# A change to a kernel

A Trainium2 kernel in raw Bass for eight cores. Each change is traced through the code before it is run; then its result is given, and at the end why.

## The inputs

From the reference program:

~~~python
D_MODEL = 1024
BATCH = 8
SEQ = 2048
DEPTH = 2
DEC_BATCH = 128
DEC_SEQ = 4
PAST_LEN = 16384
PAGE_SIZE = 128
N_MIXERS = 2
N_RET_LAYERS = (DEPTH + 1) // 2
N_SWA_LAYERS = DEPTH // 2
RET_HEADS = 4
RET_DK = 256
RET_DV = 512
RET_CHUNK = 128
SWA_Q_HEADS = 16
SWA_KV_HEADS = 4
SWA_GROUP = SWA_Q_HEADS // SWA_KV_HEADS
SWA_HEAD_DIM = 64
WINDOW = 128
SWA_BLOCK = 128
ROPE_THETA = 10000.0
D_FF = -(-8 * D_MODEL // (3 * 256)) * 256
EPS = 1e-6
kernel_name = "retnet_swa_sink_hybrid_step"
F32 = jnp.float32
def setup_inputs(seed: int = 0) -> dict:
    key = jax.random.key(seed)
    ks = jax.random.split(key, 16)
    nrm = lambda k, shape, scale: jax.random.normal(k, shape, F32) * scale
    ret_in_w = 2 * RET_HEADS * RET_DK + 2 * RET_HEADS * RET_DV
    swa_in_w = (SWA_Q_HEADS + 2 * SWA_KV_HEADS) * SWA_HEAD_DIM
    buf = min(WINDOW, PAST_LEN)
    return {
        "x_prompt": nrm(ks[0], (BATCH, SEQ, D_MODEL), 1.0),
        "x_sample": nrm(ks[1], (DEC_BATCH, DEC_SEQ, D_MODEL), 1.0),
        "state_ret": nrm(ks[2], (N_RET_LAYERS, DEC_BATCH, RET_HEADS, RET_DK, RET_DV), 0.3),
        "cache_swa_k": nrm(ks[3], (N_SWA_LAYERS, DEC_BATCH, buf, SWA_KV_HEADS, SWA_HEAD_DIM), 1.0),
        "cache_swa_v": nrm(ks[4], (N_SWA_LAYERS, DEC_BATCH, buf, SWA_KV_HEADS, SWA_HEAD_DIM), 1.0),
        "norm_mix": 1.0 + nrm(ks[5], (DEPTH, D_MODEL), 0.02),
        "norm_ffn": 1.0 + nrm(ks[6], (DEPTH, D_MODEL), 0.02),
        "w_ret_in": nrm(ks[7], (N_RET_LAYERS, D_MODEL, ret_in_w), D_MODEL ** -0.5),
        "w_ret_out": nrm(ks[8], (N_RET_LAYERS, RET_HEADS * RET_DV, D_MODEL), (RET_HEADS * RET_DV) ** -0.5),
        "w_swa_in": nrm(ks[9], (N_SWA_LAYERS, D_MODEL, swa_in_w), D_MODEL ** -0.5),
        "w_swa_out": nrm(ks[10], (N_SWA_LAYERS, SWA_Q_HEADS * SWA_HEAD_DIM, D_MODEL), (SWA_Q_HEADS * SWA_HEAD_DIM) ** -0.5),
        "swa_q_norm": 1.0 + nrm(ks[11], (N_SWA_LAYERS, SWA_HEAD_DIM), 0.02),
        "swa_k_norm": 1.0 + nrm(ks[12], (N_SWA_LAYERS, SWA_HEAD_DIM), 0.02),
        "swa_sinks": nrm(ks[13], (N_SWA_LAYERS, SWA_Q_HEADS), 1.0),
        "w_ffn_in": nrm(ks[14], (DEPTH, D_MODEL, 2 * D_FF), D_MODEL ** -0.5),
        "w_ffn_out": nrm(ks[15], (DEPTH, D_FF, D_MODEL), D_FF ** -0.5),
    }
~~~

## The kernel

This version passes the check below. Parts that the changes do not touch are left out, as marked.

~~~python
from contextlib import ExitStack
import itertools
import numpy as np
import concourse.bass as bass
import concourse.mybir as mybir
from concourse.bass_utils import run_bass_kernel_spmd
F32 = mybir.dt.float32
BF16 = mybir.dt.bfloat16
AF = mybir.ActivationFunctionType
ALU = mybir.AluOpType
AX = mybir.AxisListType
ENGS = ("pe", "act", "dve", "pool", "sp")
D = 1024
SEQ = 2048
NT = 16
NS = 64
NB = 16
TS = 4
PAST = 16384
RH, RDK, RDV = 4, 256, 512
QH, KVH, HD = 16, 4, 64
DFF = 2816
NU = DFF // 128
EPS = 1e-6
TOKS = SEQ + NS
LOOK = {"pe": 48, "act": 32, "dve": 32, "pool": 24, "sp": 24}
WINDOW = {"pe": 4000, "act": 4000, "dve": 4000, "pool": 4000, "sp": 1500}
LAT = {"pe": 0.28, "act": 0.12, "dve": 0.12, "pool": 0.15, "sp": 0.1}
SAME = {"pe": 0.0, "act": 0.06, "dve": 0.06, "pool": 0.1, "sp": 0.0}
TBL_PEN = 120
EPS_T = 0.05
RESERVE = 2
AHEAD = 12
DMA_RATE = 190e3
class Op:
    __slots__ = ("eng", "emit", "deps", "idx", "sig", "sigcnt", "slot", "cnt", "is_dma", "waits", "pre_slot_wait", "seq", "dur", "tbl", "reg", "vbs", "fin", "st",
                 "know", "prio", "nbytes")
    def __init__(self, eng, emit):
        self.eng = eng
        self.emit = emit
        self.deps = []
        self.idx = -1
        self.sig = False
        self.sigcnt = 0
        self.slot = None
# ... lines 46 to 70 left out
class PV:
# ... lines 72 to 79 left out
    def rearrange(self, pat, **kw):
        f = self.fn
        return PV(self.vb, lambda b: f(b).rearrange(pat, **kw))
    def unsqueeze(self, d):
        f = self.fn
        return PV(self.vb, lambda b: f(b).unsqueeze(d))
    def broadcast_to(self, shp):
        f = self.fn
        return PV(self.vb, lambda b: f(b).broadcast_to(shp))
# ... lines 89 to 92 left out
class Prog:
# ... lines 94 to 96 left out
        self.last_w = {}
        self.readers = {}
        self.slot_cnt = {}
        self.stack = ExitStack()
# ... lines 101 to 108 left out
    def sbuf(self, name, shape, dtype):
        return self.stack.enter_context(self.nc.sbuf_tensor(name, list(shape), dtype))
    def psum(self, name, shape, dtype):
        return self.stack.enter_context(self.nc.psum_tensor(name, list(shape), dtype))
# ... lines 113 to 115 left out
    def _first_touch(self, k, deps):
        n = self._name(k)
        ks = self.keys_of.setdefault(n, set())
# ... lines 119 to 132 left out
    def _track(self, op, reads, writes):
        deps = op.deps
# ... lines 135 to 153 left out
    def op(self, eng, emit, reads=(), writes=(), after=(), dur=0.3, tbl=None):
# ... lines 155 to 161 left out
        vs = {}
# ... lines 163 to 171 left out
    def dma(self, eng, out, in_, slot, reads=(), writes=(), new_gen=True, after=(), **kw):
        def emit(e, out=out, in_=in_, kw=kw):
            return e.dma_start(out=out, in_=in_, **kw)
        o = Op(eng, emit)
        o.is_dma = True
        self.nseq += 1
        o.seq = self.nseq
        o.prio = self.nseq + self.bias
        nb = 4
        for d_ in out.shape:
            nb *= d_
        o.nbytes = nb
        o.idx = len(self.ops[eng])
        self.ops[eng].append(o)
        o.deps.extend(after)
        c = self.slot_cnt.get(slot, 0)
        if new_gen:
            o.pre_slot_wait = c
        o.slot = slot
        o.cnt = c + 1
        self.slot_cnt[slot] = c + 1
        self._track(o, reads, writes)
        return o
# ... lines 195 to 221 left out
    def schedule(self):
# ... lines 223 to 228 left out
        for o in sorted(allops, key=lambda x: x.seq):
# ... lines 230 to 239 left out
            for d in ds.values():
                succ[id(d)].append((o, o.is_dma and d.is_dma and d in extra and d not in o.deps and o.pre_slot_wait == 0))
# ... lines 242 to 280 left out
        def decide(e):
# ... lines 282 to 294 left out
            for p, sq, i in few:
# ... lines 296 to 322 left out
                key = (q, k2, sq)
# ... lines 324 to 328 left out
        while done < total:
# ... lines 330 to 392 left out
            for s_, issue_only in succ[id(o)]:
                k = id(s_)
                tt = st + 0.1 if issue_only else (fin if s_.eng != e or o.is_dma else t_eng[e] + SAME[e])
# ... lines 396 to 407 left out
    def build(self, resched=True):
# ... lines 409 to 415 left out
        while moved:
            moved = False
            for e in ENGS:
                ops = self.ops[e]
                kn = known[e]
                while ptr[e] < len(ops):
# ... lines 422 to 445 left out
                    for k, v in sorted(need.items(), key=lambda kv: -(via[kv[0]].seq if kv[0] in via else 0)):
# ... lines 447 to 449 left out
                        o.waits.append((k, v))
                        if k[0] == "eng":
                            self.ops[k[1]][v].sig = True
                            src = self.ops[k[1]][v].know
                        else:
                            src = via[k].know if k in via else None
# ... lines 456 to 475 left out
        for e in ENGS:
            self.sems[e] = self.stack.enter_context(nc.semaphore("s_" + e))
        for s in self.slot_cnt:
            self.slot_sems[s] = self.stack.enter_context(nc.semaphore("d_" + str(s)))
# ... lines 480 to 516 left out
def build_consts():
# ... lines 518 to 531 left out
    qrow = np.zeros((RH, 128 + NS), np.float32)
    tt = np.tile(np.arange(TS, dtype=np.float32), NB)
# ... lines 534 to 537 left out
    kcol = np.zeros((128, 2 * RH), np.float32)
# ... lines 539 to 546 left out
    sdec = np.zeros((NS, RH, NS), np.float32)
# ... lines 548 to 571 left out
class Builder:
# ... lines 573 to 579 left out
        self.P = Prog(nc)
        self.din = {}
        self.dout = {}
        self.uid = 0
    def inp(self, name, shape):
        self.din[name] = self.nc.dram_tensor(name, list(shape), F32, kind="ExternalInput").ap()
        return self.din[name]
    def outp(self, name, shape):
        self.dout[name] = self.nc.dram_tensor(name, list(shape), F32, kind="ExternalOutput").ap()
        return self.dout[name]
    def init_mem(self, total_f32):
        self.R = self.P.sbuf("R", [128, total_f32], F32)
        self.R_total = total_f32 * 4
        self.live = {}
# ... lines 594 to 606 left out
        self.live[name] = (off, size)
# ... lines 608 to 641 left out
        for d_ in ap.shape[1:]:
            n *= d_
        return n
    def mm(self, out, lhsT, rhs, start, stop, reads, writes):
        return self.P.op("pe", lambda e: e.matmul(real(out), lhsT=lhsT, rhs=rhs, start=start, stop=stop), reads, writes,
                         dur=max(0.029, self._fsz(out) * 0.000422))
    def tr(self, out, in_, ident, reads, writes):
        return self.P.op("pe", lambda e: e.transpose(out=real(out), in_=in_, identity=ident), reads, writes, dur=0.06)
    _TBL = {"Silu": "silu", "Sqrt": "sqrt", "Exp": "exp", "Ln": "exp"}
    def act(self, out, in_, func, reads, writes, **kw):
        tbl = self._TBL.get(getattr(func, "name", str(func)).split(".")[-1])
        return self.P.op("act", lambda e: e.activation(out=real(out), in_=real(in_), func=func, **kw), reads, writes,
                         dur=(0.38 if "accum_out" in kw else 0.19) + self._fsz(out) * 0.000833, tbl=tbl)
    def _vd(self, out, eng):
        return 0.25 + self._fsz(out) * 0.0022 if eng == "pool" else 0.15 + self._fsz(out) * 0.00104
    def tt(self, out, in0, in1, op, reads, writes, eng="dve"):
        return self.P.op(eng, lambda e: e.tensor_tensor(out=out, in0=real(in0), in1=real(in1), op=op), reads, writes, dur=self._vd(out, eng))
    def ts(self, out, in0, s1, s2, op0, op1, reads, writes, eng="dve"):
# ... lines 660 to 664 left out
    def stt(self, out, in0, scalar, in1, op0, op1, reads, writes, eng="dve"):
        return self.P.op(eng, lambda e: e.scalar_tensor_tensor(out=out, in0=real(in0), scalar=scalar, in1=real(in1), op0=op0, op1=op1), reads, writes,
                         dur=self._vd(out, eng))
    def cp(self, out, in_, reads, writes, eng="dve"):
# ... lines 669 to 671 left out
    def memset(self, ap, val, writes, eng="dve"):
# ... lines 673 to 678 left out
    def bank(self, n=1, pin=False):
        vid = len(self.P.vb_of)
        vb = VBank(vid, n, pin)
        self.P.vb_of[vid] = vb
        return (vb, 0), [("ps", vid, j) for j in range(n)]
    def psf(self, i, n=1):
        vb, j = i
        PS = self.PS
        return PV(vb, lambda b: PS[:, b + j:b + j + n, :].rearrange("p a b -> p (a b)"))
    def psb(self, i):
        vb, j = i
        PS = self.PS
        return PV(vb, lambda b: PS[:, b + j, :].bitcast(BF16))
# ... lines 692 to 695 left out
class Mega(Builder):
    def plan_weights(self):
# ... lines 698 to 701 left out
        def rowpiece(name, w, r0, nchunk):
            pieces.append((name, [nchunk, D], w[r0:r0 + nchunk * 128, :].rearrange("(c p) n -> p c n", p=128)))
        wri, wro = d["w_ret_in"], d["w_ret_out"]
        only = self.only
        for h in range(RH if "ret" in only else 0):
            colpiece(f"rq{h}", wri, h * RDK, RDK)
            colpiece(f"rk{h}", wri, RH * RDK + h * RDK, RDK)
            colpiece(f"rv{h}", wri, 2 * RH * RDK + h * RDV, RDV)
            colpiece(f"rg{h}", wri, 2 * RH * RDK + RH * RDV + h * RDV, RDV)
            rowpiece(f"ro{h}", wro, h * RDV, RDV // 128)
        def ffn(l):
            wi, wo = d[f"w_ffn_in{l}"], d[f"w_ffn_out{l}"]
            u0 = 0
            for gi, G in enumerate(FFN_GROUPS):
                colpiece(f"fg{l}_{gi}", wi, u0 * 128, G * 128)
                colpiece(f"fu{l}_{gi}", wi, DFF + u0 * 128, G * 128)
                rowpiece(f"fo{l}_{gi}", wo, u0 * 128, G)
# ... lines 719 to 721 left out
        if "swa" in only:
            for j in range(3):
                colpiece(f"si{j}", d["w_swa_in"], j * 512, 512)
            rowpiece("so", d["w_swa_out"], 0, 8)
        if "ffn1" in only:
            ffn(1)
        self.W = {}
        self.wkey = {}
# ... lines 730 to 736 stand in the diff
                ptr = 0
            ev = [x for x in live if not (ptr + n <= x[0] or x[0] + x[1] <= ptr)]
            live = [x for x in live if x not in ev]
            live.append((ptr, n, name))
            v = self.WA[:, ptr:ptr + n].rearrange("p (a b) -> p a b", a=shp[0])
# ... lines 742 to 752 stand in the diff
            w = self.P.last_w.get(key)
            rs = self.P.readers.get(key, [])
            assert op.deps is not None
            op.deps.extend(rs)
            if w is not None:
                op.deps.append(w)
# ... lines 759 to 768 stand in the diff
        self.norm_ctx = {}
    def rsq(self, out, in_, n, keys):
        self.ts(in_, in_, EPS, None, ALU.add, None, keys, keys, eng="pool")
        self.tt(out, in_, self.mhalf[0:n, :].broadcast_to(list(in_.shape)), ALU.pow, keys + ["mhalf"], keys, eng="pool")
    def norm_tile(self, gi, t, part="ab"):
        n = 128 if t < NT else NS
        if "a" in part:
            i = self.norm_cnt % 2
            self.norm_cnt += 1
            self.norm_ctx[t] = i
            hb, hk = self.hbs[i], f"hb{i}"
            st = self.nst[:, i, :]
            sk = ("nst", i)
            xk = ("X", t)
            x = self.X[0:n, t, :]
            self.act(hb[0:n, :], x, AF.Square, [xk], [hk, sk], scale=D ** -0.5, accum_out=st[0:n, 0:1])
            self.rsq(st[0:n, 1:2], st[0:n, 0:1], n, [sk])
            self.act(hb[0:n, :], x, AF.Copy, [xk, sk], [hk], scale=st[0:n, 1:2])
        if "b" in part:
            i = self.norm_ctx.pop(t)
            hb, hk = self.hbs[i], f"hb{i}"
            bi, bk = self.bank()
            pb = self.psb(bi).rearrange("p (a b) -> p a b", a=8)
            for c in range(8):
                self.tr(pb[:, c, 0:n], hb[0:n, c * 128:(c + 1) * 128], self.ident[0:n, 0:n], [hk, "ident"], bk)
            self.tt(self.HT[:, :, t * 128:t * 128 + n], pb[:, :, 0:n], self.gainT[:, gi, :].unsqueeze(2).broadcast_to([128, 8, n]), ALU.mult,
                    bk + ["gainT"], [("HT", t)])
    def retention(self, next_norm):
        P = self.P
        lg = _ret_lg()
        g128 = [float(np.exp(np.float32(128.0) * lg[h])) for h in range(RH)]
        g4 = [float(np.exp(np.float32(4.0) * lg[h])) for h in range(RH)]
        A = self.alloc
        rcos, rsin = self.rcos, self.rsin
# ... lines 803 to 810 stand in the diff
        ta = A("ta", [512], F32); tb = A("tb", [512], F32)
        vc = [A(f"vc{i}", [512], BF16) for i in range(2)]; sg4 = A("sg4", [4, 512], BF16)
        sTm = [A(f"sTm{i}", [128], BF16) for i in range(2)]
        ktok = [A(f"ktok{i}", [256], BF16) for i in range(2)]
        gated = A("gated", [512], BF16); oTg = A("oTg", [4, 128], BF16)
        Sf = A("Sf", [2, 512], F32); Sb = A("Sb", [2, 512], BF16)
        rst = A("rst", [2, 4], F32)
        qr_s = A("qr_s", [2, NS], BF16); kr_s = A("kr_s", [2, NS], BF16); qd_s = A("qd_s", [2, NS], BF16)
        v_s = A("v_s", [512], BF16); sg_s = A("sg_s", [512], BF16); ktok_s = A("ktok_s", [256], BF16)
        sTm_s = A("sTm_s", [NS], BF16)
        qpad = [A(f"qpad{i}", [2, NS], BF16) for i in range(2)]
        kpad = [A(f"kpad{i}", [256], BF16) for i in range(2)]
        S0 = [A(f"S0_{i}", [2, 512], F32) for i in range(2)]
        S0b = A("S0b", [2, 512], BF16)
        for i in range(2):
            self.memset(qpad[i], 0.0, [f"qpad{i}"])
        HT, X, ident = self.HT, self.X, self.ident
        state, ss_out, sp_out = self.din["state"], self.dout["ss_out"], self.dout["sp_out"]
        gcnt = [0]
        pend_nb = []
        def rope(ps_i, keys, n, tok0, out, outkey, scale):
# ... lines 832 to 842 stand in the diff
            w = self.W[wname]
            for oc in range(2):
                for dc in range(8):
                    self.mm(self.psf((bi[0], bi[1] + oc))[:, 0:n], w[:, dc, oc * 128:(oc + 1) * 128], HT[:, dc, tok0:tok0 + n],
                            dc == 0, dc == 7, [self.wkey[wname]] + htkeys, [bk[oc]])
            return bi, bk
        def proj_tm(wname, n, tok0, htkeys):
            bi, bk = self.bank(1)
            w = self.W[wname]
            for dc in range(8):
                self.mm(self.psf(bi)[0:n, :], HT[:, dc, tok0:tok0 + n], w[:, dc, :], dc == 0, dc == 7,
                        [self.wkey[wname]] + htkeys, bk)
            return bi, bk
        def gn_elem(n, o_bank, o_keys, sgbuf, sgkey):
            i = gcnt[0] % 2
            gcnt[0] += 1
            r_ = rst[:, i, :]; rk = ("rst", i)
            self.act(gated[0:n, :], self.psf(o_bank)[0:n, :], AF.Square, o_keys, ["gated", rk], scale=RDV ** -0.5, accum_out=r_[0:n, 0:1])
            self.rsq(r_[0:n, 2:3], r_[0:n, 0:1], n, [rk])
            self.stt(gated[0:n, :], self.psf(o_bank)[0:n, :], r_[0:n, 2:3], sgbuf[0:n, :], ALU.mult, ALU.mult,
                     o_keys + [rk, sgkey], ["gated"])
        def gn_tr(n):
            ti, tk = self.bank()
            pb = self.psb(ti).rearrange("p (a b) -> p a b", a=8)
            for ec in range(4):
                self.tr(pb[:, ec, 0:n], gated[0:n, ec * 128:(ec + 1) * 128], ident[0:n, 0:n], ["gated", "ident"], tk)
            self.act(oTg[:, :, 0:n], pb[:, 0:4, 0:n], AF.Copy, tk, ["oTg"])
        def gn_out(h, n, xt):
            yi, yk = self.bank(2)
            wo = self.W[f"ro{h}"]
            for hf in range(2):
                for ec in range(4):
                    self.mm(self.psf((yi[0], yi[1] + hf))[0:n, :], oTg[:, ec, 0:n], wo[:, ec, hf * 512:(hf + 1) * 512], ec == 0, ec == 3,
                            ["oTg", self.wkey[f"ro{h}"]], [yk[hf]])
            xv = X[0:n, xt, :]
            self.tt(xv, xv, self.psf(yi, 2)[0:n, :], ALU.add, [("X", xt)] + yk, [("X", xt)])
            if h == RH - 1 and "nonext" not in self.dbg:
                if n == 128:
                    next_norm(xt, "a")
                    pend_nb.append(xt)
                else:
                    next_norm(xt)
        for h in range(RH):
            P.dma("sp", decT, c["c_decT"][:, h, :], slot="c2", writes=["decT"])
# ... lines 887 to 920 stand in the diff
            for s in range(4):
                tok0 = s * 512
                htk = [("HT", 4 * s + i) for i in range(4)]
                qb = qr[s % 2]; kb = kr[s % 2]; qbk = f"qr{s % 2}"; kbk = f"kr{s % 2}"
                bi, bk = proj_fm(f"rq{h}", 512, tok0, htk)
                rope(bi, bk, 512, tok0, qb, qbk, 1.0)
                bi, bk = proj_fm(f"rk{h}", 512, tok0, htk)
                rope(bi, bk, 512, tok0, kb, kbk, 1.0 / 16.0)
# ... lines 929 to 934 stand in the diff
                    t0 = cidx * 128
                    hk1 = [("HT", cidx)]
                    i2 = cidx % 2
                    qdb = qd[i2]; qdk = f"qd{i2}"
                    stb = sTm[i2]; stk = f"sTm{i2}"
                    ktb = ktok[i2]; ktk = f"ktok{i2}"
                    vcb = vc[i2]; vck = f"vc{i2}"
# ... lines 942 to 944 left out
                    s0k = f"S0_{r}"; qpk = f"qpad{r}"; kpk = f"kpad{r}"
                    ti, tk = self.bank()
                    pb = self.psb(ti).rearrange("p (a b) -> p a b", a=8)
                    for hf in range(2):
                        self.tr(pb[:, hf, :], kb[:, hf, c0:c0 + 128], ident, [kbk, "ident"], tk)
                    self.act(ktb, pb[:, 0:2, :].rearrange("p a b -> p (a b)"), AF.Copy, tk + ["kcol"], [ktk], scale=kcol[:, h:h + 1])
                    self.act(S0b.rearrange("p a b -> p (a b)"), S0[r].rearrange("p a b -> p (a b)"), AF.Copy, [s0k], ["S0b"])
                    self.cp(qpad[r][:, :, 4 * b:4 * b + 4], qd_s[:, :, 4 * b:4 * b + 4], ["qd_s"], [qpk])
                    self.ts(kpad[r][0:NS, :], ktok_s[0:NS, :], rowmask[0:NS, b:b + 1], None, ALU.mult, None, ["ktok_s", "rowmask"], [kpk])
                    bi, bk = proj_tm(f"rv{h}", 128, t0, hk1)
                    self.act(vcb, self.psf(bi), AF.Copy, bk, [vck])
                    ui, uk = self.bank(2)
                    for hf in range(2):
                        self.mm(self.psf((ui[0], ui[1] + hf)), ktb[:, hf * 128:(hf + 1) * 128], vcb, True, True, [ktk, vck], [uk[hf]])
                    Sfv = Sf.rearrange("p a b -> p (a b)")
                    self.stt(Sfv, Sfv, g128[h], self.psf(ui, 2), ALU.mult, ALU.add, ["Sf"] + uk, ["Sf"])
# ... lines 961 to 974 left out
                    si, sk_ = self.bank()
# ... lines 976 to 1010 left out
    def ffn(self, l, last, next_norm=None):
        P = self.P
        A = self.alloc
# ... lines 1014 to 1018 left out
        HT, X = self.HT, self.X
        tiles = [(s * 512, 512, [("HT", 4 * s + i) for i in range(4)]) for s in range(4)] + [(SEQ, NS, [("HT", NT)])]
        ng = len(FFN_GROUPS)
        uidx = 0
        for gi, G in enumerate(FFN_GROUPS):
            wg, wu, wo = self.W[f"fg{l}_{gi}"], self.W[f"fu{l}_{gi}"], self.W[f"fo{l}_{gi}"]
            kg, ku, ko = self.wkey[f"fg{l}_{gi}"], self.wkey[f"fu{l}_{gi}"], self.wkey[f"fo{l}_{gi}"]
            for si, (tok0, n, htk) in enumerate(tiles):
                ab = aT[si % 2]; abk = f"aT{t}{si % 2}"
                for u in range(G):
                    sb = sgl[uidx % 2]; sbk = f"sgl{t}{uidx % 2}"
                    uidx += 1
                    g2_, gk2 = self.bank(2)
                    gi_, gk = g2_, gk2[0:1]
                    ui_, uk = (g2_[0], 1), gk2[1:2]
                    for dc in range(8):
                        self.mm(self.psf(gi_)[:, 0:n], wg[:, dc, u * 128:(u + 1) * 128], HT[:, dc, tok0:tok0 + n], dc == 0, dc == 7,
                                [kg] + htk, gk)
                    for dc in range(8):
                        self.mm(self.psf(ui_)[:, 0:n], wu[:, dc, u * 128:(u + 1) * 128], HT[:, dc, tok0:tok0 + n], dc == 0, dc == 7,
                                [ku] + htk, uk)
                    self.act(sb[:, 0:n], self.psf(gi_)[:, 0:n], AF.Silu, gk, [sbk])
                    self.tt(ab[:, u, 0:n], sb[:, 0:n], self.psf(ui_)[:, 0:n], ALU.mult, [sbk] + uk, [(abk, u)])
                pend_norm = []
                for tt_ in range((n + 127) // 128):
                    m = min(128, n - tt_ * 128)
                    xt = (tok0 // 128 + tt_) if tok0 < SEQ else NT
                    yi, yk = self.bank(2)
                    for hf in range(2):
                        for u in range(G):
# ... lines 1049 to 1055 stand in the diff
                        if xt < NT:
                            P.dma("sp", self.dout["yp"][xt * 128:(xt + 1) * 128, :], xv, slot="yo", reads=[("X", xt)], new_gen=False)
                        else:
# ... lines 1059 to 1064 stand in the diff
        c = self.din
        scos = A("scos", [NT + 1, 32], F32); ssin = A("ssin", [NT + 1, 32], F32)
        gq = A("gq", [2, 64], F32)
        esink = A("esink", [16], F32); esinkp = A("esinkp", [16], F32)
        ones = A("ones", [128], BF16)
        P.dma("sp", scos, c["c_scos"][:, :, :], slot="c0", writes=["scos"])
        P.dma("sp", ssin, c["c_ssin"][:, :, :], slot="c1", writes=["ssin"])
        P.dma("sp", gq[:, 0, :], c["swa_q_norm"][0:1, :].partition_broadcast(128), slot="c5", writes=[("gq", 0)])
        P.dma("sp", gq[:, 1, :], c["swa_k_norm"][0:1, :].partition_broadcast(128), slot="c8", writes=[("gq", 1)])
        P.dma("sp", esink, c["swa_sinks"][0:1, :].partition_broadcast(128), slot="c6", writes=["esink"])
        for hk_ in range(4):
            for hf in range(2):
                for g_ in range(2):
                    hd = 4 * hk_ + 2 * g_ + hf
                    col = hk_ * 4 + hf * 2 + g_
                    P.dma("sp", esinkp[:, col:col + 1], c["swa_sinks"][0:1, hd:hd + 1].partition_broadcast(128), slot="c7",
                          writes=[("esinkp", col)], new_gen=False)
        self.memset(ones, 1.0, ["ones"])
        self.swa_c = (scos, ssin, gq, esink, esinkp, ones)
    def swa(self, next_norm):
        P = self.P
        A = self.alloc
        c = self.din
        HT, X, ident = self.HT, self.X, self.ident
        scos, ssin, gq, esink, esinkp, ones = self.swa_c
        band, cmask, nmask = self.band, self.cmask, self.nmask
# ... lines 1091 to 1109 left out
        wso, kso = self.W["so"], self.wkey["so"]
# ... lines 1111 to 1160 left out
        def front_tr(n_, fr):
# ... lines 1162 to 1166 left out
            ti, tk = self.bank()
            pb = self.psb(ti).rearrange("p (a b) -> p a b", a=8)
# ... lines 1169 to 1171 left out
            ti, tk = self.bank()
            pb = self.psb(ti).rearrange("p (a b) -> p a b", a=8)
# ... lines 1174 to 1176 left out
        def scores(n_, hk_):
# ... lines 1178 to 1182 left out
            si, sk_ = self.bank(2)
# ... lines 1184 to 1189 left out
            src = self.psf(si, 2).rearrange("p (h x) -> p h x", h=2)[:, :, 0:w_].rearrange("p h (k x) -> p h k x", k=nkb)
# ... lines 1191 to 1221 left out
        def o_tr(n_):
            ti, tk = self.bank()
            pb = self.psb(ti).rearrange("p (a b) -> p a b", a=8)
            for cc in range(8):
                self.tr(pb[:, cc, :], o_n[:, 2 * cc:2 * cc + 2, :].rearrange("p a b -> p (a b)"), ident, [("o_n", cc // 4), "ident"], tk)
            self.act(oT, pb, AF.Copy, tk, ["oT"])
        def o_mm(n_):
            yi, yk = self.bank(2)
            for hf in range(2):
                for cc in range(8):
                    self.mm(self.psf((yi[0], hf)), oT[:, cc, :], wso[:, cc, hf * 512:(hf + 1) * 512], cc == 0, cc == 7, ["oT", kso], [yk[hf]])
            xv = X[:, n_, :]
            self.tt(xv, xv, self.psf(yi, 2), ALU.add, [("X", n_)] + yk, [("X", n_)])
            next_norm(n_, "a")
        for n_ in range(nblk):
            if n_ == 0:
                front_tr(0, front(128, 0, [("HT", 0)], 0, mk_vdst(0), False))
            fr = None
            for pr in range(2):
                scores(n_, 2 * pr)
                scores(n_, 2 * pr + 1)
                if pr == 0 and n_ + 1 < nblk:
                    fr = front(128, (n_ + 1) * 128, [("HT", n_ + 1)], n_ + 1, mk_vdst(n_ + 1), n_ + 1 == NT - 1)
                pvmm(n_, 2 * pr)
                pvmm(n_, 2 * pr + 1)
            if fr is not None:
                front_tr(n_ + 1, fr)
            o_tr(n_)
            o_mm(n_)
# ... lines 1251 to 1258 stand in the diff
        pn = A("pn", [16, NS], BF16)
        kc = [A(f"kc{i}", [256], F32) for i in range(2)]; vcc = [A(f"vcc{i}", [256], F32) for i in range(2)]
        kcd = A("kcd", [4, 2, 64], BF16); vcd = [A(f"vcd{i}", [4, 2, 64], BF16) for i in range(2)]
        kTc = A("kTc", [4, 128], BF16); pc = [A(f"pc{i}", [16, TS], BF16) for i in range(2)]
        def vdst_s(ps, bk):
            self.act(vfs[0:NS, :], ps[0:NS, 256:512], AF.Copy, bk, ["vfs"])
            self.act(vdn[0:NS], ps[0:NS, 256:512].rearrange("p (a b) -> p a b", a=4).unsqueeze(2).broadcast_to([NS, 4, 2, 64]), AF.Copy,
                     bk, ["vdn"])
        q_r, qrk, kdup, kdk = front(NS, SEQ, [("HT", NT)], NT, vdst_s, True)
        self.free("qa", "qb_", "sq", "tabs0", "tabs1", "sst")
        dsb = A("dsb", [16, NS], F32); o_sn = A("o_sn", [16, NS], BF16)
        for b in range(NB):
            P.dma("sp", ks_out[b, 124:128, :], kf[4 * b:4 * b + 4, :], slot="kso2", reads=["kf"], new_gen=False)
            P.dma("sp", vs_out[b, 124:128, :], vfs[4 * b:4 * b + 4, :], slot="vso2", reads=["vfs"], new_gen=False)
        ti, tk = self.bank()
        pb = self.psb(ti).rearrange("p (a b) -> p a b", a=8)
        for cc in range(8):
            self.tr(pb[:, cc, 0:NS], q_r[0:NS, 2 * cc:2 * cc + 2, :].rearrange("p a b -> p (a b)"), ident[0:NS, 0:NS], [qrk, "ident"], tk)
        self.act(qT_s, pb[:, :, 0:NS], AF.Copy, tk, ["qT_s"])
        ti, tk = self.bank()
        pb = self.psb(ti).rearrange("p (a b) -> p a b", a=8)
        for hk_ in range(4):
            self.tr(pb[:, hk_, 0:NS], kdup[0:NS, hk_, :, :].rearrange("p a b -> p (a b)"), ident[0:NS, 0:NS], [kdk, "ident"], tk)
        self.act(kTd_s, pb[:, 0:4, 0:NS], AF.Copy, tk, ["kTd_s"])
        si, sk_ = self.bank(2)
        for hf in range(2):
# ... lines 1285 to 1308 left out
        for b in range(NB):
# ... lines 1310 to 1317 left out
            ti, tk = self.bank()
            pb = self.psb(ti).rearrange("p (a b) -> p a b", a=8)
# ... lines 1320 to 1322 left out
            si, sk_ = self.bank(2)
# ... lines 1324 to 1328 left out
            pc4 = pcb.rearrange("p (k h g) t -> p k h (g t)", k=4, h=2)
            for hf in range(2):
                self.act(pc4[:, :, hf, :], self.psf((si[0], si[1] + hf))[:, 0:32].rearrange("p (k x) -> p k x", k=4), AF.Exp, [sk_[hf]], [pck],
                         scale=HD ** -0.5)
# ... lines 1333 to 1346 left out
        for hk_ in range(4):
            sl = slice(hk_ * 256, (hk_ + 1) * 256)
            self.tt(o_sn[:, 4 * hk_:4 * hk_ + 4, :].rearrange("p x (b t) -> p b x t", t=TS),
                    oacc[:, sl].rearrange("p (b x t) -> p b x t", x=4, t=TS), dsf[:, sl].rearrange("p (b x t) -> p b x t", x=4, t=TS),
                    ALU.mult, [ok_[hk_ // 2], "dsb"], ["o_sn"])
        xv = X[0:NS, NT, :]
        for hf2 in range(2):
            yi, yk = self.bank(2)
            for hf in range(2):
                idx = 0
                for hk_ in range(4):
                    for g_ in range(2):
                        cch = 2 * hk_ + g_
                        lh = o_sn[hf * 64:(hf + 1) * 64, hk_ * 4 + hf * 2 + g_, :]
                        self.mm(self.psf((yi[0], yi[1] + hf))[0:NS, :], lh, wso[hf * 64:(hf + 1) * 64, cch, hf2 * 512:(hf2 + 1) * 512],
                                idx == 0, idx == 7, ["o_sn", kso], [yk[hf]])
                        idx += 1
            xh = xv[:, hf2 * 512:(hf2 + 1) * 512]
            for hf in range(2):
                self.tt(xh, xh, self.psf((yi[0], yi[1] + hf))[0:NS, :], ALU.add, [("X", NT), yk[hf]], [("X", NT)])
        next_norm(NT)
        self.free("scos", "ssin", "gq", "esink", "esinkp", "ones",
                  "q_r0", "kdup0", "kdup1", "kf",
                  "vfs", "vdn", "qT_s", "kTd_s", "pn", "kc0", "kc1", "vcc0", "vcc1", "kcd", "vcd0", "vcd1", "kTc", "pc0", "pc1",
                  "dsb", "o_sn")
    def build(self, consts):
# ... lines 1373 to 1379 stand in the diff
        for k, v in consts.items():
            inp(k, v.shape)
        outp("yp", [SEQ, D]); outp("ys", [NS, D]); outp("sp_out", [RH, RDK, RDV]); outp("ss_out", [NB, RH, RDK, RDV])
        outp("kp", [128, 256]); outp("vp", [128, 256]); outp("ks", [NB, 128, 256]); outp("vs", [NB, 128, 256])
        st = self.stage
        if isinstance(st, (set, frozenset, tuple, list)):
            self.only = set(st)
# ... lines 1387 to 1390 left out
        self.X = self.alloc("Xbuf", [NT + 1, D], F32)
        self.HT = self.alloc("HTbuf", [8, TOKS], BF16)
        self.WA = self.alloc("WAbuf", [W_ELEMS], BF16)
        self.ident = self.alloc("ident", [128], BF16)
        self.mhalf = self.alloc("mhalf", [1], F32)
        self.memset(self.mhalf, -0.5, ["mhalf"])
        P.dma("pool", self.ident, self.din["c_ident"][:, :], slot="cid", writes=["ident"])
        self.band = self.alloc("band", [2, 128], BF16)
        self.cmask = self.alloc("cmask", [TS], BF16)
# ... lines 1400 to 1419 stand in the diff
            self.retention(nn(1))
        else:
            self.free("rcos", "rsin")
            for t in allt:
                self.norm_tile(1, t)
        if "dumpx" in self.dbg:
            for t in range(NT):
                P.dma("sp", self.dout["yp"][t * 128:(t + 1) * 128, :], self.X[:, t, :], slot="yo", reads=[("X", t)], new_gen=False)
# ... lines 1428 to 1431 left out
        else:
            for t in allt:
                self.norm_tile(2, t)
        if "swa" in only:
            self.swa(nn(3))
        else:
            for t in allt:
                self.norm_tile(3, t)
# ... lines 1440 to 1449 left out
        m = Mega(stage=stage)
        nc = m.build(consts)
        _CACHE[stage] = (nc, consts)
    return _CACHE[stage]
def kernel(x_prompt, x_sample, state_ret, cache_swa_k, cache_swa_v, norm_mix, norm_ffn,
           w_ret_in, w_ret_out, w_swa_in, w_swa_out, swa_q_norm, swa_k_norm, swa_sinks,
           w_ffn_in, w_ffn_out, _stage=99):
# ... lines 1457 to 1463 stand in the diff
    }
    shared.update(consts)
    in_maps = []
    for c in range(8):
        m = dict(shared)
        m["xp"] = f(x_prompt[c])
        m["xs"] = f(x_sample[NB * c:NB * (c + 1)]).reshape(NS, D)
        m["state"] = f(state_ret[0, NB * c:NB * (c + 1)])
        m["ck"] = f(cache_swa_k[0, NB * c:NB * (c + 1)]).reshape(NB, 128, 256)
        m["cv"] = f(cache_swa_v[0, NB * c:NB * (c + 1)]).reshape(NB, 128, 256)
        in_maps.append(m)
    res = run_bass_kernel_spmd(nc, in_maps, core_ids=list(range(8)))
    rs = res.results
    y_p = np.stack([r["yp"] for r in rs], 0).astype(np.float32)
    y_s = np.concatenate([r["ys"].reshape(NB, TS, D) for r in rs], 0).astype(np.float32)
    st_p = np.stack([r["sp_out"] for r in rs], 0)[None].astype(np.float32)
    st_s = np.concatenate([r["ss_out"] for r in rs], 0)[None].astype(np.float32)
    k_p = np.stack([r["kp"].reshape(128, KVH, HD) for r in rs], 0)[None].astype(np.float32)
    v_p = np.stack([r["vp"].reshape(128, KVH, HD) for r in rs], 0)[None].astype(np.float32)
    k_s = np.concatenate([r["ks"].reshape(NB, 128, KVH, HD) for r in rs], 0)[None].astype(np.float32)
    v_s = np.concatenate([r["vs"].reshape(NB, 128, KVH, HD) for r in rs], 0)[None].astype(np.float32)
    return (y_p, y_s, st_p, st_s, k_p, v_p, k_s, v_s)
~~~

## The check

Each version is built for the chip and then run in the instruction-level simulator with its race detector on. The run must end, and the outputs must be finite and agree with the reference within bounds. A version can fail by a data race, a semaphore race, a deadlock, NaN or inf, wrong values, a read of memory that it has not written, or a refusal by the build. The simulator fills memory that was never written with NaN and refuses most reads of bytes that still belong to an earlier tile.

## Change 1, to the kernel above

~~~diff
--- before.py
+++ after.py
@@ -730,7 +730,8 @@
         live = []
         ptr = 0
         self.evictions = []
-        prev_w = None
+        prev_w = []
+        self.wop = {}
         for i, (name, shp, src) in enumerate(pieces):
             n = int(np.prod(shp))
             if ptr + n > W_ELEMS:
@@ -742,11 +743,32 @@
             self.W[name] = v
             key = ("W", name)
             self.wkey[name] = key
-            op = self.P.dma("pool", v, src, slot=("w", i % 8), writes=[key], after=([prev_w] if prev_w is not None else []))
-            prev_w = op
+            op = self.P.dma("pool", v, src, slot=("w", i % 8), writes=[key], after=prev_w[-2:-1])
+            prev_w.append(op)
+            self.wop[name] = op
+            if i == 1:
+                self.load_rope(0)
+            elif i == 3:
+                self.load_rope(4, prev_w[2:3])
+            elif i == 4:
+                self.load_rope(1, prev_w[3:4])
+            elif i == 5:
+                self.load_rope(2, prev_w[4:5])
+                self.load_rope(3, prev_w[4:5])
+            elif i == 7:
+                self.load_late(prev_w[6:7])
             for x in ev:
                 self.evictions.append((op, x[2]))
             ptr += n
+    def load_rope(self, s, after=()):
+        a, n = s * 512, 512 if s < 4 else NS
+        for buf, nm in ((self.rcos, "rcos"), (self.rsin, "rsin")):
+            self.P.dma("pool", buf[:, a:a + n], self.din["c_" + nm][:, a:a + n], slot=("pc", nm, s), writes=[(nm, s)], after=after)
+    def load_late(self, after):
+        d = self.din
+        self.P.dma("pool", self.band, d["c_band"][:, :, :], slot="pc2", writes=["band"], after=after)
+        self.P.dma("pool", self.cmask, d["c_cmask"][:, :], slot="pc3", writes=["cmask"], after=after)
+        self.P.dma("pool", self.nmask[0:NS], d["c_nmask"][:, :], slot="pc4", writes=["nmask"], after=after)
     def resolve_evictions(self):
         for op, name in self.evictions:
             key = ("W", name)
@@ -759,10 +781,7 @@
     def norm_setup(self):
         P = self.P
         self.gainT = self.alloc("gainT", [4, 8], F32)
-        srcs = [("norm_mix", 0), ("norm_ffn", 0), ("norm_mix", 1), ("norm_ffn", 1)]
-        for i, (nm, l) in enumerate(srcs):
-            P.dma("sp", self.gainT[:, i, :], self.din[nm][l:l + 1, :].rearrange("o (c p) -> p (o c)", p=128), slot="gT",
-                  writes=["gainT"], new_gen=False, allow_slow_non_contiguous=True)
+        P.dma("sp", self.gainT, self.din["norms"][:, :, :], slot="gT", writes=["gainT"])
         self.hbs = [self.alloc(f"hb{i}", [D], BF16) for i in range(2)]
         self.nst = self.alloc("nst", [2, 4], F32)
         self.norm_cnt = 0
@@ -803,8 +822,6 @@
         decT = A("decT", [128], F32); qrow = A("qrow", [128 + NS], F32); kcol = A("kcol", [2 * RH], F32)
         sdec = A("sdec", [NS], F32); rowmask = A("rowmask", [NB], F32)
         c = self.din
-        P.dma("sp", kcol, c["c_kcol"][:, :], slot="c4", writes=["kcol"])
-        P.dma("sp", rowmask[0:NS], c["c_rowmask"][:, :], slot="c6", writes=["rowmask"])
         qr = [A(f"qr{i}", [2, 512], BF16) for i in range(2)]
         kr = [A(f"kr{i}", [2, 512], BF16) for i in range(2)]
         qd = [A(f"qd{i}", [2, 128], BF16) for i in range(2)]
@@ -832,11 +849,11 @@
             x1 = self.psf(ps_i)[:, 0:n]; x2 = self.psf((ps_i[0], ps_i[1] + 1))[:, 0:n]
             cs = rcos[:, tok0:tok0 + n]; sn = rsin[:, tok0:tok0 + n]
             a = ta[:, 0:n]; b_ = tb[:, 0:n]
-            self.stt(a, x1, scale, cs, ALU.mult, ALU.mult, [keys[0], "rcos"], ["ta"])
-            self.stt(b_, x2, scale, sn, ALU.mult, ALU.mult, [keys[1], "rsin"], ["tb"])
+            self.stt(a, x1, scale, cs, ALU.mult, ALU.mult, [keys[0], ("rcos", tok0 // 512)], ["ta"])
+            self.stt(b_, x2, scale, sn, ALU.mult, ALU.mult, [keys[1], ("rsin", tok0 // 512)], ["tb"])
             self.tt(out[:, 0, 0:n], a, b_, ALU.subtract, ["ta", "tb"], [outkey])
-            self.stt(a, x2, scale, cs, ALU.mult, ALU.mult, [keys[1], "rcos"], ["ta"])
-            self.stt(b_, x1, scale, sn, ALU.mult, ALU.mult, [keys[0], "rsin"], ["tb"])
+            self.stt(a, x2, scale, cs, ALU.mult, ALU.mult, [keys[1], ("rcos", tok0 // 512)], ["ta"])
+            self.stt(b_, x1, scale, sn, ALU.mult, ALU.mult, [keys[0], ("rsin", tok0 // 512)], ["tb"])
             self.tt(out[:, 1, 0:n], a, b_, ALU.add, ["ta", "tb"], [outkey])
         def proj_fm(wname, n, tok0, htkeys):
             bi, bk = self.bank(2)
@@ -887,34 +904,44 @@
             P.dma("sp", qrow, c["c_qrow"][:, h, :], slot="c3", writes=["qrow"])
             P.dma("sp", sdec[0:NS], c["c_sdec"][:, h, :], slot="c5", writes=["sdec"])
             if h == 0:
-                self.norm_tile(0, NT)
+                P.dma("sp", kcol, c["c_kcol"][:, :], slot="c4", writes=["kcol"])
+                P.dma("sp", rowmask[0:NS], c["c_rowmask"][:, :], slot="c6", writes=["rowmask"])
+                self.load_x(NT, after=[self.wop["rv0"]])
+                for t in range(4, 8):
+                    self.load_x(t, after=[self.wop["rv0"]])
                 for t in range(NT if "normup" in self.dbg else 4):
                     self.norm_tile(0, t)
-            st_keys = [("HT", NT)]
-            bi, bk = proj_fm(f"rq{h}", NS, SEQ, st_keys)
-            rope(bi, bk, NS, SEQ, qr_s, "qr_s", 1.0)
-            bi, bk = proj_fm(f"rk{h}", NS, SEQ, st_keys)
-            rope(bi, bk, NS, SEQ, kr_s, "kr_s", 1.0 / 16.0)
-            self.tt(qd_s, qr_s, qrow[:, 128:128 + NS].unsqueeze(1).broadcast_to([128, 2, NS]), ALU.mult, ["qr_s", "qrow"], ["qd_s"])
-            bi, bk = proj_tm(f"rv{h}", NS, SEQ, st_keys)
-            self.act(v_s[0:NS, :], self.psf(bi)[0:NS, :], AF.Copy, bk, ["v_s"])
-            bi, bk = proj_tm(f"rg{h}", NS, SEQ, st_keys)
-            self.act(sg_s[0:NS, :], self.psf(bi)[0:NS, :], AF.Silu, bk, ["sg_s"])
-            ti, tk = self.bank()
-            pb = self.psb(ti).rearrange("p (a b) -> p a b", a=8)
-            for hf in range(2):
-                self.tr(pb[0:NS, hf, :], kr_s[:, hf, :], ident, ["kr_s", "ident"], tk)
-            self.act(ktok_s[0:NS, :], pb[0:NS, 0:2, :].rearrange("p a b -> p (a b)"), AF.Copy, tk + ["kcol"], ["ktok_s"],
-                     scale=kcol[0:NS, RH + h:RH + h + 1])
-            si, sk_ = self.bank()
-            for hf in range(2):
-                self.mm(self.psf(si)[0:NS, 0:NS], kr_s[:, hf, :], qr_s[:, hf, :], hf == 0, hf == 1, ["kr_s", "qr_s"], sk_)
-            self.tt(sTm_s[0:NS, :], self.psf(si)[0:NS, 0:NS], sdec[0:NS, :], ALU.mult, sk_ + ["sdec"], ["sTm_s"])
-            osi, osk = self.bank(1, True)
-            self.mm(self.psf(osi)[0:NS, :], sTm_s[0:NS, :], v_s[0:NS, :], True, False, ["sTm_s", "v_s"], osk)
+                self.norm_tile(0, NT)
+            def sample_pre():
+                st_keys = [("HT", NT)]
+                bi, bk = proj_fm(f"rq{h}", NS, SEQ, st_keys)
+                rope(bi, bk, NS, SEQ, qr_s, "qr_s", 1.0)
+                bi, bk = proj_fm(f"rk{h}", NS, SEQ, st_keys)
+                rope(bi, bk, NS, SEQ, kr_s, "kr_s", 1.0 / 16.0)
+                self.tt(qd_s, qr_s, qrow[:, 128:128 + NS].unsqueeze(1).broadcast_to([128, 2, NS]), ALU.mult, ["qr_s", "qrow"], ["qd_s"])
+                bi, bk = proj_tm(f"rv{h}", NS, SEQ, st_keys)
+                self.act(v_s[0:NS, :], self.psf(bi)[0:NS, :], AF.Copy, bk, ["v_s"])
+                bi, bk = proj_tm(f"rg{h}", NS, SEQ, st_keys)
+                self.act(sg_s[0:NS, :], self.psf(bi)[0:NS, :], AF.Silu, bk, ["sg_s"])
+                ti, tk = self.bank()
+                pb = self.psb(ti).rearrange("p (a b) -> p a b", a=8)
+                for hf in range(2):
+                    self.tr(pb[0:NS, hf, :], kr_s[:, hf, :], ident, ["kr_s", "ident"], tk)
+                self.act(ktok_s[0:NS, :], pb[0:NS, 0:2, :].rearrange("p a b -> p (a b)"), AF.Copy, tk + ["kcol"], ["ktok_s"],
+                         scale=kcol[0:NS, RH + h:RH + h + 1])
+                si, sk_ = self.bank()
+                for hf in range(2):
+                    self.mm(self.psf(si)[0:NS, 0:NS], kr_s[:, hf, :], qr_s[:, hf, :], hf == 0, hf == 1, ["kr_s", "qr_s"], sk_)
+                self.tt(sTm_s[0:NS, :], self.psf(si)[0:NS, 0:NS], sdec[0:NS, :], ALU.mult, sk_ + ["sdec"], ["sTm_s"])
+                osi, osk = self.bank(1, True)
+                self.mm(self.psf(osi)[0:NS, :], sTm_s[0:NS, :], v_s[0:NS, :], True, False, ["sTm_s", "v_s"], osk)
+                return osi, osk
             for b in range(2):
                 P.dma("sp", S0[b % 2], state[b, h].rearrange("(c p) e -> p c e", p=128), slot=("s0", b % 2),
-                      writes=[f"S0_{b % 2}"])
+                      writes=[f"S0_{b % 2}"], after=[self.wop["rv0"]])
+            if h == 0:
+                for t in range(8, NT):
+                    self.load_x(t, after=[self.wop["rg0" if t < 12 else "ro0"]])
             self.memset(Sf, 0.0, ["Sf"])
             self.memset(Sb, 0.0, ["Sb"])
             prev = None
@@ -929,6 +956,8 @@
                 for cc in range(4):
                     bi, bk = proj_tm(f"rg{h}", 128, tok0 + cc * 128, [("HT", 4 * s + cc)])
                     self.act(sg4[:, cc, :], self.psf(bi), AF.Silu, bk, [("sg4", cc)])
+                if s == 0:
+                    osi, osk = sample_pre()
                 for cc in range(4):
                     cidx = s * 4 + cc
                     c0 = cc * 128
@@ -1049,7 +1078,7 @@
                             self.mm(self.psf((yi[0], yi[1] + hf))[0:m, :], ab[:, u, tt_ * 128:tt_ * 128 + m], wo[:, u, hf * 512:(hf + 1) * 512],
                                     u == 0, u == G - 1, [(abk, u), ko], [yk[hf]])
                     xv = X[0:m, xt, :]
-                    self.tt(xv, xv, self.psf(yi, 2)[0:m, :], ALU.add, [("X", xt)] + yk, [("X", xt)])
+                    self.mark = self.tt(xv, xv, self.psf(yi, 2)[0:m, :], ALU.add, [("X", xt)] + yk, [("X", xt)])
                     if next_norm is not None and gi == ng - 1:
                         pend_norm.append(xt)
                     if last and gi == ng - 1:
@@ -1059,6 +1088,9 @@
                             P.dma("sp", self.dout["ys"][:, :], xv, slot="yo", reads=[("X", xt)], new_gen=False)
                 for xt in pend_norm:
                     next_norm(xt)
+            if l == 0 and gi == 0:
+                P.dma("sp", self.dout["ks"][:, 0:124, :], self.din["ck"][:, 4:128, :], slot="kso", after=[self.mark])
+                P.dma("sp", self.dout["vs"][:, 0:124, :], self.din["cv"][:, 4:128, :], slot="vso", after=[self.mark])
     def swa_consts(self):
         P = self.P
         A = self.alloc
@@ -1251,8 +1283,6 @@
             next_norm(n_, "b")
         ck, cv = c["ck"], c["cv"]
         ks_out, vs_out = self.dout["ks"], self.dout["vs"]
-        P.dma("sp", ks_out[:, 0:124, :], ck[:, 4:128, :], slot="kso")
-        P.dma("sp", vs_out[:, 0:124, :], cv[:, 4:128, :], slot="vso")
         self.free("vf", "vaug0", "vaug1", "vaug2", "qT0", "qT1", "kTd0", "kTd1", "kTd2", "pT0", "pT1", "o_n", "oT", "dn")
         vfs = A("vfs", [256], F32); vdn = A("vdn", [4, 2, 64], BF16)
         qT_s = A("qT_s", [8, NS], BF16); kTd_s = A("kTd_s", [4, NS], BF16)
@@ -1373,7 +1403,7 @@
         P = self.P
         inp, outp = self.inp, self.outp
         inp("xp", [SEQ, D]); inp("xs", [NS, D]); inp("state", [NB, RH, RDK, RDV]); inp("ck", [NB, 128, 256]); inp("cv", [NB, 128, 256])
-        inp("norm_mix", [2, D]); inp("norm_ffn", [2, D])
+        inp("norms", [128, 4, 8])
         inp("w_ret_in", [D, 6144]); inp("w_ret_out", [2048, D]); inp("w_swa_in", [D, 1536]); inp("w_swa_out", [D, D])
         inp("swa_q_norm", [1, 64]); inp("swa_k_norm", [1, 64]); inp("swa_sinks", [1, 16])
         inp("w_ffn_in0", [D, 2 * DFF]); inp("w_ffn_in1", [D, 2 * DFF]); inp("w_ffn_out0", [DFF, D]); inp("w_ffn_out1", [DFF, D])
@@ -1400,20 +1430,18 @@
         self.nmask = self.alloc("nmask", [NS], BF16)
         self.rcos = self.alloc("rcos", [TOKS], BF16)
         self.rsin = self.alloc("rsin", [TOKS], BF16)
-        cdin = self.din
-        P.dma("pool", self.rcos, cdin["c_rcos"][:, :], slot="pc0", writes=["rcos"])
-        P.dma("pool", self.rsin, cdin["c_rsin"][:, :], slot="pc1", writes=["rsin"])
-        P.dma("pool", self.band, cdin["c_band"][:, :, :], slot="pc2", writes=["band"])
-        P.dma("pool", self.cmask, cdin["c_cmask"][:, :], slot="pc3", writes=["cmask"])
-        P.dma("pool", self.nmask[0:NS], cdin["c_nmask"][:, :], slot="pc4", writes=["nmask"])
-        P.dma("sp", self.X[0:NS, NT, :], self.din["xs"][:, :], slot=("x", NT), writes=[("X", NT)])
-        xl = []
-        for t in range(NT):
-            xl.append(P.dma("sp", self.X[:, t, :], self.din["xp"][t * 128:(t + 1) * 128, :], slot=("x", t), writes=[("X", t)],
-                            after=([xl[t - 4]] if t >= 4 else [])))
+        self.norm_setup()
+        xl = [None] * (NT + 1)
+        def load_x(t, after=()):
+            if t < NT:
+                xl[t] = P.dma("sp", self.X[:, t, :], self.din["xp"][t * 128:(t + 1) * 128, :], slot=("x", t), writes=[("X", t)], after=after)
+            else:
+                xl[t] = P.dma("sp", self.X[0:NS, NT, :], self.din["xs"][:, :], slot=("x", NT), writes=[("X", NT)], after=after)
+        self.load_x = load_x
+        for t in range(4):
+            load_x(t)
         self.plan_weights()
         only = self.only
-        self.norm_setup()
         nn = lambda gi, le=False: (lambda t, part="ab": self.norm_tile(gi, t, part))
         allt = list(range(NT)) + [NT]
         if "ret" in only:
@@ -1457,7 +1485,7 @@
     nc, consts = _get_program(_stage)
     f = lambda a: np.ascontiguousarray(np.asarray(a, dtype=np.float32))
     shared = {
-        "norm_mix": f(norm_mix), "norm_ffn": f(norm_ffn),
+        "norms": f(np.stack([norm_mix[0], norm_ffn[0], norm_mix[1], norm_ffn[1]], 0).reshape(4, 8, 128).transpose(2, 0, 1)),
         "w_ret_in": f(w_ret_in[0]), "w_ret_out": f(w_ret_out[0]), "w_swa_in": f(w_swa_in[0]), "w_swa_out": f(w_swa_out[0]),
         "swa_q_norm": f(swa_q_norm), "swa_k_norm": f(swa_k_norm), "swa_sinks": f(swa_sinks),
         "w_ffn_in0": f(w_ffn_in[0]), "w_ffn_in1": f(w_ffn_in[1]), "w_ffn_out0": f(w_ffn_out[0]), "w_ffn_out1": f(w_ffn_out[1]),
~~~

### Trace

1. The diff, in order.
- `plan_weights`: `prev_w` becomes a list; weight DMA i waits on `prev_w[-2:-1]` instead of on DMA i-1; `self.wop` is filled; `load_rope` and `load_late` are issued after pieces 1, 3, 4, 5 and 7.
- `load_rope`: ten DMAs with keys `(nm, s)` and slots `("pc", nm, s)`. `load_late`: `band`, `cmask`, `nmask`.
- `norm_setup`: one `gainT` DMA from the new input `norms`.
- `retention`: `kcol` and `rowmask` loads move; `rope` reads keyed slices; X loads are spread out with `after`; the sample part becomes `sample_pre`, called at s == 0; S0 loads get an `after`.
- `ffn`/`swa`: `self.mark`; the `kso`/`vso` copies move into ffn 0.
- `build`/`kernel`: `norms` [128,4,8]; `norm_setup` moves up; `load_x`.

2. `gainT`. The host stacks four rows, reshapes to (4,8,128) and transposes to (128,4,8), so element [p,i,c] is `norm_i[c*128+p]`. The old pattern `"o (c p) -> p (o c)"` gave the same element, and the row order mix0, ffn0, mix1, ffn1 is unchanged. One DMA writes the whole [128,4,8] tile, and `norm_tile` reads it under the key `"gainT"`. Values agree.

3. Rope slices. Is every slice written before it is read? `rope` is called with tok0 = 0, 512, 1024, 1536 and SEQ = 2048, so tok0 // 512 is 0, 1, 2, 3, 4. `load_rope(s)` covers 512 columns from s*512, and s = 4 covers 64 from 2048. All five are issued in `plan_weights`, ahead of `retention`. The fp32-to-bf16 cast stays on the pool queue, where the Trainium skill's DMA page puts casts. The `after` slices hold one existing op each: at i = 3 `prev_w[2:3]` is rv0, at i = 5 `prev_w[4:5]` is ro0, at i = 7 `prev_w[6:7]` is rk1. Semaphore slots grow by eight.

4. X loads. Tiles 0 to 3 load in `build`, and `norm_tile(0, 0..3)` reads them. Tile NT and tiles 4 to 7 load in the h == 0 block, NT before `self.norm_tile(0, NT)`. Tiles 8 to 15 load before the s loop. The norms of tiles 4 to 15 lie in lines left out; HT from s = 1 on needs them, and the printed block before the s loop norms only tiles 0 to 3 and NT, so they fall after the loads. `rv0`, `rg0` and `ro0` are pieces 2, 3 and 4, and each chains back to the first pieces through i-2. No cycle is formed.

5. `sample_pre`. Does the chunk loop see its results? It runs at s == 0 before `for cc in range(4)` of the chunks, and returns `osi, osk` to the enclosing scope. `qd_s`, `ktok_s`, `sTm_s`, `v_s` and `sg_s` are tracked by key. `kcol` and `rowmask` are loaded in the h == 0 block before their first printed reads. The pinned bank is taken later than before, and its open accumulation starts with `True, False` as before. Bank choice itself lies in lines left out.

6. Cache copies. `ks[:, 0:124]` and the later `ks_out[b, 124:128]` do not overlap, and the sources are inputs. `self.mark` takes the return of `tt`, which returns `self.P.op(...)`; the end of `op` is left out, though every helper returns its value. Slots `kso` and `vso` are used once each.

7. Weight slots. With two chains in flight, could two DMAs share a semaphore? Slot `("w", i % 8)` has new generations with `pre_slot_wait = c`, so DMA i waits for DMA i-8. Pieces i and i+1 use different slots. That part is ordered.

8. Weight bytes. What protects the readers of an evicted piece? The lines are `live = [x for x in live if x not in ev]` and `self.evictions.append((op, x[2]))`. A piece x leaves `live` as soon as one new piece A touches any part of it, and only A receives x's readers in `resolve_evictions`. If the next piece B lands in the rest of x, x is no longer in `live`, and B gets no dependency on x's readers. Formerly B waited on A through `after=[prev_w]`, and A waited on x's readers, which covered it.

9. Now B = i+1 waits on `prev_w[-2:-1]`, that is piece i-1, and not on A = i. Can B fit wholly inside x, so that no later victim protects it? Sizes per partition: rq and rk hold 8*256 = 2048 elements each, rv, rg and ro 4096 each. Successive rq_h and rk_h together fill one 4096 piece unless the ring lines them up with an older rq/rk pair. `W_ELEMS` is left out. Two trial sizes:
- 20480: rq2 takes [12288,14336) and evicts ro0 at [12288,16384); rk2 takes [14336,16384), evicts nothing, and waits only on ro1, which waited on rg0's readers. ro0 is read by `gn_out` after those.
- 24576: rk2 takes the second half of rg0 and waits on ro1, which waited on rv0's readers; those normally come after rg0's on the PE queue, so this trial may stay ordered.

10. The FFN has the same shape. NU = 22, and each of fg, fu, fo holds G*1024 elements; `FFN_GROUPS` is left out. With groups of 4 and a last group of 2, in the 24576 ring, fg0_5 lands on the first half of fg0_3 and fu0_5 on the second. fu0_5 then waits on fo0_4, which waited only on fo0_2's readers, while group 3 still reads fg0_3. A ring of 32768 would align the retention pieces, but X at 69632 bytes, HT at 33792 and 65536 for WA come to 168960, leaving about 43 KiB of the roughly 208 KiB usable, which the retention buffers plus rope tables overrun.

11. Does the pool queue close it? Both DMAs are issued there, and the Trainium skill's DMA page says a semaphore wait is done by the issuing sequencer before dispatch. If A stands ahead of B in that queue, B is issued after A's waits and is safe. But `schedule` orders ops by readiness and priority, and no printed edge ties B behind A. While A waits for x's readers, B becomes ready once piece i-1 has landed, and may go first. The choosing lines are left out, so this order is likely and not proved.

12. Correction to step 7: slot order closes only the semaphore; it does not order B's write against x's readers on the PE.

13. Weighing. The norms, rope slices, X loads, sample block and cache copies hold. The remaining fault is the lost A-to-B edge: a weight DMA may overwrite the second half of an evicted piece while matmuls still read it. It needs ring offsets and a schedule that are not printed, yet the mixed piece sizes make the offsets probable. The forecast is an unordered weight write against matmul reads in SBUF; a pass remains possible if the queue order happens to hold.

Verdict before the run: it fails with a data race (chance of passing: 42 in 100).

### Result

The version failed with a data race.

~~~text
RaceCondition: Single-core race (core 0)
WRITE(R) without proper synchronization with prior op READ(R) which is PE instruction #5535, but this WRITE is only synchronized with PE instructions through #5492. The current op is SDMA packets on SWDGE queue 0 (qPoolDynamic) engines 0,1,2,3,4,5,6,7,8,9,10,11,12,13,14,15 (#53 on engine 0).
Prior Instruction I-6379 :  PE Matmult out=[dt.float32@PS_set+1536:[[4096, 128], [1, 512]]] in=[dt.bfloat16@R_set+39040:[[106300, 128], [1, 512]], dt.bfloat16@R_set+72192:[[106300, 128], [1, 128]]] start_tensor_calc=False stop_tensor_calc=False tile_size=(128, 128) tile_position=(0, 0) 
Current Instruction I-18646 :  PL DMACopy out=[dt.bfloat16@R_set+72192:[[106300, 128], [512, 8], [1, 512]]] in=[dt.float32@w_swa_in_set+1024:[[1536, 128], [196608, 8], [1, 512]]] queue=qPoolDynamic mode=Copy oob_is_err=True cce_op=AluOpType.bypass single_packet=False ant_dge_precooked=False  update:S[d_('w', 0)]+=16
~~~

## Trying a fix

Steps 8 and 9 found it. The write is `si2` (columns from 1024, slot `('w', 0)`); PE #5535, a `dc` = 2 FFN matmul, still reads a likely evicted `fu0_4` at 72192. `si2` waits on `si0`, covering PE only through #5492. `live` must keep uncovered remainders.

~~~diff
--- before.py
+++ after.py
@@ -739,4 +739,8 @@
             ev = [x for x in live if not (ptr + n <= x[0] or x[0] + x[1] <= ptr)]
             live = [x for x in live if x not in ev]
+            for a, m, nm in ev:
+                for lo, hi in ((a, min(a + m, ptr)), (max(a, ptr + n), a + m)):
+                    if lo < hi:
+                        live.append((lo, hi - lo, nm))
             live.append((ptr, n, name))
             v = self.WA[:, ptr:ptr + n].rearrange("p (a b) -> p a b", a=shp[0])
~~~

Each later piece that lands on a remainder now meets the old name in `ev`, so `resolve_evictions` gives it that piece's readers. The two chains stay. The added waits were implied by the old single chain, so a cycle is unlikely; no semaphore or byte of SBUF is added. The schedule moves, and the detector stopped at its first report, so a later fault in the sliding-window layer or second FFN could still show. Chance of passing: 85 in 100.

The patched version passed the check.

The run confirms that listing the uncovered remainders removes the race. It does not confirm the offsets behind `fu0_4`, which rest on left-out `W_ELEMS` and `FFN_GROUPS`; the patched version was not run on a chip. The patch cures the fault: the missing dependency is added for the bytes that need it. It gives up only the overlap of such a load with the old piece's reads, counted per piece and not per byte; the two chains stay.

## Why change 1 failed

The Trainium skill's overview says that engines run in parallel and synchronise only through semaphores, so a load that reuses weight bytes needs a wait reaching their last matmul reader. Before the change `after=([prev_w] if prev_w is not None else [])` gave it through the preceding load, although `live` had already dropped the piece. A chip would be exposed too: new weights could land under running matmuls (not run).

The trace in hindsight. The forecast was right. Step 8 decided it, naming the lost eviction edge, and step 9 the `prev_w[-2:-1]` wait; both hold. Steps 9 and 10 tried ring sizes and groups that are not printed. Step 10's groups of 4 with a last group of 2 were a guess: in a 24576 ring they would put `si2` at 18432, whereas the message, with X, HT and WA taken as contiguous from the start of R, puts it 20480 elements into the ring. Groups of 4, 4, 4, 4, 3, 3 would fit that offset in the same ring. With them `si2` runs past the end of `fu0_4`, so the load need not lie wholly inside the old piece, as step 9 asked; it is enough that it overlaps the remainder and that no other wait of the load covers the old piece's readers. Step 11 rested on left-out scheduler lines. The result settles its doubt: `si2` was not held behind `si1`'s wait, since that wait would have covered the read. The patched version keeps the rope, X-load and cache-copy lines, and they held in the simulator.

To carry over. When a chain of buffer loads is loosened so that load i no longer waits on load i-1, check that every load overlapping an old piece is still ordered after the readers of the bytes it takes, directly or through another wait, including a piece that an earlier load has already struck from the list.
